# A change to a kernel

A Trainium2 kernel in raw Bass. Each change is traced through the code before it is run; then its result is given, and at the end why.

## The inputs

From the reference program:

~~~python
D_MODEL = 1024
BATCH = 1
SEQ = 256
DEPTH = 1
PLE_DIM = 256
EPS = 1e-6
GLA_HEADS = 4
GLA_DK = D_MODEL // 2 // GLA_HEADS
GLA_DV = D_MODEL // GLA_HEADS
GLA_RANK = 16
GLA_TAU = 16.0
GLA_CHUNK = 64
GLA_QK_W = GLA_HEADS * GLA_DK
GLA_V_W = GLA_HEADS * GLA_DV
ATT_GROUPS = ((128, 1), (512, 4), (2048, 16))
ATT_HEADS_PER_GROUP = 4
ATT_HEAD_DIM = 128
N_ATT_GROUPS = len(ATT_GROUPS)
N_ATT_HEADS = N_ATT_GROUPS * ATT_HEADS_PER_GROUP
ATT_W = ATT_HEADS_PER_GROUP * ATT_HEAD_DIM
ATT_BLOCK = 128
REL_BUCKETS = 32
REL_MAX_DIST = 2048
D_FF = 4 * D_MODEL
NEG_INF = -1e30
SPLIT_SIZES = (GLA_QK_W, GLA_QK_W, GLA_V_W, GLA_V_W, GLA_RANK,
               N_ATT_GROUPS * 3 * ATT_W, 2 * D_MODEL)
IN_COLS = sum(SPLIT_SIZES)
DEPTH_2 = 2
CHUNK = 64
N_MIXERS = 2
N_CONV_LAYERS = (DEPTH_2 + 1) // 2
N_MLA_LAYERS = DEPTH_2 // 2
D_FF_2 = 2816
FFN_RES_WEIGHT = 0.5
CONV_WIDTH = 31
N_HEADS = 8
QK_NOPE = 128
QK_ROPE = 64
V_HEAD = 128
Q_LORA = 512
KV_LORA = 256
Q_BLOCK = 128
def setup_inputs(seed=0):
    out = dict(first_inputs(seed))
    for name, value in second_inputs(seed + 1).items():
        if name != "x":
            out[name + "_2"] = value
    return out
def setup_inputs(seed=0):
    import zlib
    import numpy as np
    out = dict(_drawn_inputs(seed))
    spreads = {}
    factors = {'ln1': 3.483,
     'b_a': 3.555,
     'gla_gn': 7.559,
     'ln2': 3.054,
     'ln3': 54.508,
     'ffn_norm1_2': 5.117,
     'mix_norm_2': 4.343,
     'ffn_norm2_2': 5.973,
     'conv_norm_2': 4.15,
     'mla_q_norm_2': 8.0,
     'mla_kv_norm_2': 8.0,
     'final_norm_2': 8.084}
    for name, (base, spread) in spreads.items():
        noise = np.random.default_rng([zlib.crc32(name.encode()), seed]).standard_normal(out[name].shape)
        drawn = base * np.exp(spread * noise) if base else spread * noise
        out[name] = __import__('jax').numpy.asarray(drawn.astype(out[name].dtype))
    for name, factor in factors.items():
        out[name] = (out[name] * factor).astype(out[name].dtype)
    return out
~~~

## The kernel

This version passes the check below. Parts that the changes do not touch are left out, as marked.

~~~python
from contextlib import ExitStack
import numpy as np
import concourse.bass as bass
from concourse import mybir
F32 = mybir.dt.float32
F32R = mybir.dt.float32r
I32 = mybir.dt.int32
ACT = mybir.ActivationFunctionType
ALU = mybir.AluOpType
AX_X = mybir.AxisListType.X
P = 128
D = 1024
T = 256
NT = T // P
NC = D // P
EPS = 1e-6
W = 256
RAW = 4
RING = 8
# ... lines 20 to 22 left out
GLA_H, GLA_DK, GLA_DV, GLA_RANK, GLA_CHUNK = 4, 128, 256, 16, 64
GLA_QK, GLA_V = GLA_H * GLA_DK, GLA_H * GLA_DV
ATT_GROUPS = ((128, 1), (512, 4), (2048, 16))
ATT_G, ATT_H, HD = 3, 4, 128
ATT_W = ATT_H * HD
# ... lines 28 to 30 left out
CONV_W = 31
MLA_H, NOPE, ROPE, VH, Q_LORA, KV_LORA = 8, 128, 64, 128, 512, 256
MLA_CHUNK = 64
ROPE_THETA = 10000.0
# ... lines 35 to 41 stand in the diff
GAINS = (("ln1", 8), ("ln2", 8), ("ln3", 8), ("gla_gn", 8), ("ln_f", 8), ("ffn_norm1_2", 16),
         ("mix_norm_2", 16), ("ffn_norm2_2", 16), ("conv_norm_2", 8), ("mla_q_norm_2", 4),
         ("mla_kv_norm_2", 2), ("final_norm_2", 8))
GAIN_AT, _n = {}, 0
for _name, _c in GAINS:
    GAIN_AT[_name] = _n
# ... lines 48 to 74 left out
def lin(const, coeff, i):
    return const if i is None or coeff == 0 else i * coeff + const
class Phase:
    def __init__(self, name, src, groups, kns, moving, evac, layout="F", width=W, loop=None):
        self.name, self.src, self.groups, self.kns = name, src, groups, kns
        self.moving, self.evac, self.layout, self.width, self.loop = moving, evac, layout, width, loop
        self.k0 = [sum(kns[:j]) for j in range(len(kns))]
    def segments(self):
# ... lines 83 to 85 left out
        first, per, turns = self.loop
# ... lines 87 to 89 left out
    def block(self, g, j):
        return self.block0 + g * len(self.kns) + j
def program(nc, a, out):
    with ExitStack() as ctx:
        def sb(name, shape, dt=F32):
            return ctx.enter_context(nc.sbuf_tensor(name, shape, dt))
        def sem(name):
            return ctx.enter_context(nc.semaphore(name))
        guard = nc.sbuf_tensor("plain", [P, 64, T], F32)
        plain = guard.__enter__()
        guard.__exit__(None, None, None)
        parts = sb("parts", [P, 32, 2, T], F32R)
        raw = sb("raw", [P, RAW, 4, W])
# ... lines 103 to 109 stand in the diff
        t2, gated = work[:, 0:2, :], work[:, 2:4, :]
        sq = sb("sq", [P, 2, 2, T])
        acc = sb("acc", [P, 2, T])
        root = sb("root", [P, T])
        rstd = sb("rstd", [P, T])
        rstd2 = sb("rstd2", [P, T])
        root_tok = sb("root_tok", [P, NT])
        rstd_tok = sb("rstd_tok", [P, NT])
        ident = sb("ident", [P, P])
        ones = sb("ones", [P, P])
# ... lines 120 to 126 stand in the diff
        sin = sb("sin", [P, T])
        consts = sb("consts", [P, 2])
        blast = sb("blast", [P, 16])
        sbias = sb("sbias", [P, 2, ATT_G, T])
        logit = sb("logit", [P, 9 * P])
        probT = work[:, :, :].rearrange("p a b -> p (a b)")[:, 0:9 * P]
        wa2 = sbias[0:GLA_RANK + 1, 1, 0:2, :].rearrange("p a b -> p (a b)")
# ... lines 134 to 140 stand in the diff
        bias_dram = nc.dram_tensor("bias_rows", (ATT_G, ATT_H, BIAS_N), F32, kind="Internal").ap()
        ps = ctx.enter_context(nc.psum_tensor("ps", [P, 2, 2, 512], F32))
        misc = ctx.enter_context(nc.psum_tensor("misc", [P, 4, 512], F32))
        misc_flat = misc[:, :, :].rearrange("p a b -> p (a b)")
        def units(u, n=1):
            return plain[:, u:u + n, :]
        def flat(u, n=1):
            return plain[:, u:u + n, :].rearrange("p a b -> p (a b)")
        def bcast(ap, n):
            return ap.unsqueeze(1).to_broadcast([P, n, ap.shape[-1]])
        relout = flat(56, 5)[0:ATT_H, 0:ATT_G * BIAS_N]
        def rows(ap):
            return ap.rearrange("(k p) n -> p k n", p=P)
# ... lines 154 to 159 stand in the diff
        def wide(ap, at, n):
            v = rows(ap)
            return lambda g, k, m: [(0, n, v[:, k:k + m, at:at + n])]
# ... lines 163 to 167 left out
        K8 = [4, 4]
# ... lines 169 to 172 left out
        def from_parts(c):
            return lambda k: parts[:, c + k, :, :]
        phases = []
        def add(*args, **kw):
            phases.append(Phase(*args, **kw))
# ... lines 178 to 182 left out
        for g in (2, 0, 1):
            at, u = COL_ATT + g * 3 * ATT_W, 24 + 12 * g
# ... lines 185 to 196 left out
        def ffn(w, i, nxt):
            add(f"{w}_up{i}", pair_cols(a[f"{w}_w1_2"][i], a[f"{w}_w3_2"][i]), 2 * FF2 // W, K8, from_xa,
                ("swiglu",), loop=(2, 4, 4))
            add(f"{w}_down{i}", cols(a[f"{w}_w2_2"][i]), 4, K22, from_parts(0), ("resid", 0.5, nxt))
        gn = GAIN_AT
# ... lines 202 to 208 stand in the diff
        add("mla_a", cols(w_a), 3, K8, from_xa, ("keep_sq", 0))
        krows = rows(w_a)[:, :, Q_LORA + KV_LORA:]
# ... lines 211 to 220 left out
        by = {p.name: p for p in phases}
# ... lines 222 to 241 left out
        after = {"w_out": "mlp1", "mlp2": "w_pg", "pw2": "ffn2_up0", "ffn1_down0": "pw1", "ffn2_down0": "ffn1_up1",
                 "ffn1_down1": "mla_a", "w_o": "ffn2_up1"}
        norms, pairs, sums = {}, {}, 0
        for name, n in (("w_in", 4), ("mlp1", 4), ("w_pg", 4), ("ln_f", 4), ("ffn1_up0", 4), ("pw1", 4), ("conv", 4),
                        ("ffn2_up0", 4), ("ffn1_up1", 4), ("mla_a", 4), ("cq", 2), ("ckv", 1), ("ffn2_up1", 4),
                        ("final", 4)):
# ... lines 248 to 253 stand in the diff
                   "ffn2_up0": "ffn2_up0", "ffn1_up1": "ffn1_up1", "mla_a": "mla_a", "ffn2_up1": "ffn2_up1",
# ... lines 255 to 262 stand in the diff
            n, at = ng * P, par * 3 * P
            return (logit[:, at:at + n], logit[:, at + n:at + 3 * n], probT[:, at:at + n],
                    probT[:, at + n:at + 3 * n], stat[:, 8 * par:8 * par + 6])
# ... lines 266 to 273 left out
        s_rows = sem("s_rows")
        s_setup = sem("s_setup")
        s_x = sem("s_x")
        s_p = sem("s_p")
        s_rel = sem("s_rel")
# ... lines 279 to 291 stand in the diff
        gate_out = sem("gate_out")
        new_x = sem("new_x")
        squared = sem("squared")
        summed = sem("summed")
        norm_sum = sem("norm_sum")
        norm_root = sem("norm_root")
        norm_read = sem("norm_read")
        kept = sem("kept")
        const_ready = sem("const_ready")
        dve = sem("dve")
        actq = sem("actq")
        pool = sem("pool")
        s_pe = sem("s_pe")
        s_dv = sem("s_dv")
        s_ac = sem("s_ac")
# ... lines 307 to 334 left out
        def pe_did(e, n):
            e.wait_ge(s_pe, order["pe"][n])
# ... lines 337 to 342 left out
        block = ctx.enter_context(nc.Block())
        @block.sync
        def _(sp):
            at = 0
            for name, n in GAINS:
                v = a[name]
                v = v if len(v.shape) == 1 else v.rearrange("a n -> (a n)")
                sp.dma_start(gain_rows[at:at + n, :], v.rearrange("(c p) -> c p", p=P)).then_inc(s_rows, 16)
# ... lines 351 to 353 left out
            sp.dma_start(ropec[:, :], a["rope_c"]).then_inc(s_setup, 16)
            sp.dma_start(posi, a["positions_2"][0].partition_broadcast(P)).then_inc(s_setup, 16)
            sp.dma_start(onehot, a["bias_c"].rearrange("b g j -> b (g j)")).then_inc(s_setup, 16)
            sp.dma_start(relrow[0:REL_BUCKETS, :], a["rel_bias"]).then_inc(s_setup, 16)
            sp.dma_start(wa2[0:GLA_RANK, :], a["w_a2"][0]).then_inc(s_setup, 16)
            sp.dma_start(wa2[GLA_RANK:GLA_RANK + 1, :], a["b_a"]).then_inc(s_setup, 16)
            def load(p, g, j, s0, i, per):
                if s0 >= RAW:
                    sp.wait_ge(lo_done, lin(s0 - RAW + 1, RING, i))
                kn = p.kns[j]
                if p.evac[0] in ("swiglu", "glu"):
                    where = (lin(g // 2, per // 2, i), g % 2)
                else:
# ... lines 367 to 382 stand in the diff
                        for g in groups:
                            for j in range(len(p.kns)):
                                load(p, g, j, p.block(g, j), None, 0)
# ... lines 386 to 391 left out
            sp.dma_start(out[0].rearrange("(t p) n -> p t n", p=P),
                         flat(0, 8).rearrange("p (t n) -> p t n", t=NT)).then_inc(s_out, 16)
            sp.wait_ge(s_out, 16)
# ... lines 395 to 399 left out
        def _(pe):
            mm = nc.tensor.matmul
            def product_group(p, g, i, per, first):
                bank = (p.group0 + g) % 2
                if p.group0 + g >= 2:
                    pe.wait_ge(val_done, lin(p.group0 + g - 1, per, i))
                nk = sum(p.kns)
                for j, kn in enumerate(p.kns):
                    s = p.block(g, j)
                    slot = s % RING
                    pe.wait_ge(lo_done, lin(s + 1, RING if i is not None else 0, i))
                    for kk in range(kn):
                        k = p.k0[j] + kk
                        if first:
                            pe.wait_ge(ready, p.ready + k + 1)
# ... lines 415 to 433 stand in the diff
                if norms[name] >= 1:
                    pe.wait_ge(norm_root, norms[name])
                for c in range(2):
                    last = mm(misc[:, 3, 0:T], ones[:, :], acc[:, c, :], start=(c == 0), stop=(c == 1),
                              skip_group_check=True)
                if token:
                    for t in range(NT):
                        for c in range(2):
                            last = mm(misc[:, 3, T + t:T + t + 1], acc[:, c, t * P:(t + 1) * P], ones[:, 0:1],
                                      start=False, stop=(c == 1), skip_group_check=True)
                last.then_inc(norm_sum, 1)
            def transpose_to(dst, src, n=P):
                return nc.tensor.transpose(dst, src, ident[0:n, 0:n])
            pe.wait_ge(const_ready, 1)
            pe.wait_ge(s_rows, 16 * len(GAINS))
            transpose_to(ps[:, 0, 0, 0:GAIN_N], gain_rows, GAIN_N).then_inc(s_pe, 1)
# ... lines 450 to 531 left out
            def attend(name, step, ng, qk, value, bias, masked=0, par=0):
# ... lines 533 to 552 left out
                if step == "pv":
                    ac_did(pe, f"{name}.pT")
                    o = misc[:, 3, 0:T] if ng > 1 else ps[:, 0, par, 0:T]
                    for g in range(ng):
                        mm(o[:, 0:P], value(g, 0), p0[:, g * P:(g + 1) * P], start=(g == 0), stop=False,
                           skip_group_check=True)
# ... lines 559 to 564 left out
            def att_head(h, step):
                if step == "qk":
                    pe.wait_ge(s_bias[h % 2], 16 * (h // 2 + 1))
                    if h == 0:
                        pe.wait_ge(kept, by["att_v1"].kept0 + 2)
# ... lines 570 to 575 left out
            def conv_pair(i):
                pe.wait_ge(s_shift[i % 2], SHIFTS * (i // 2 + 1))
                pe.wait_ge(conv_w_ready, 5 if i < 2 else NC)
                for c in range(2):
# ... lines 580 to 586 stand in the diff
                if step == "qk" and h == 0:
                    dv_did(pe, "rope_k")
# ... lines 589 to 596 left out
            for p in phases:
                for groups, turns in p.segments():
# ... lines 599 to 603 left out
                    for g in groups:
# ... lines 605 to 613 left out
                        if p.name == "w_pg" and g == 2:
                            pe.wait_ge(s_p, 16)
                            for k in range(2):
                                for t in range(NT):
                                    last = transpose_to(misc[:, 0, k * T + t * P:k * T + (t + 1) * P],
# ... lines 619 to 627 stand in the diff
                if p.name == "hr":
                    gla_step(4)
                if p.name == "att_q2":
                    gla_step(5)
# ... lines 632 to 639 stand in the diff
                if p.name == "ukv_v":
                    pe.wait_ge(kept, by["ukv_v"].kept0 + 4)
# ... lines 642 to 646 left out
                    mm(misc[:, 2, 0:T], ropec[:, 1:1 + P], plain[:, 6, :], start=True, stop=True).then_inc(s_pe, 1)
# ... lines 648 to 662 left out
        def _(act):
            act_fn = nc.scalar.activation
            mine = [0]
            def step(ins):
                mine[0] += 1
                ins.then_inc(actq, 1)
                act.wait_ge(actq, mine[0])
            sides = [0]
            def settle():
                sides[0] += 1
                act.wait_ge(s_ac, sides[0])
            def round_block(p, g, j, s0, i):
                slot, kn = s0 % RING, p.kns[j]
                act.wait_ge(raw_landed[s0 % RAW], lin(landed[s0], 16 * RING // RAW, i))
                if s0 >= RING:
                    act.wait_ge(used, lin(s0 - RING + 1, RING, i))
                nc.scalar.copy(wsplit[:, slot, 0:kn, 0, 0:p.width], raw[:, s0 % RAW, 0:kn, 0:p.width]
                               ).then_inc(hi_done, 1)
            def ahead(p, g, j, i):
                s = p.block(g, j) + ROUND_AHEAD
                if i is None:
                    if s < len(blocks):
                        round_block(*locate(s), s, None)
# ... lines 686 to 701 stand in the diff
            def norm_step(name, features=D, token=False):
                n = norms[name]
# ... lines 704 to 717 stand in the diff
                    act_fn(units(p.evac[2] + 2 * g, 2), t1[:, :, :], p.evac[1]).then_inc(gate_out, 1)
                if kind in ("swiglu", "glu") and g % 2 == 0:
                    n = p.gate0 + g // 2
                    act.wait_ge(gate_in, lin(n + 1, per // 2, i))
# ... lines 722 to 727 left out
            def gla_step(k):
                if k == 0:
                    dv_did(act, "abs")
                    step(act_fn(flat(28, 4), flat(28, 4), ACT.Exp, scale=-1.0))
                    nc.scalar.activation(flat(28, 4), flat(28, 4), ACT.Ln, bias=1.0).then_inc(s_ac, 1)
                    settle()
                if k == 1:
                    dv_did(act, "b")
                    act_fn(flat(40, 4), flat(36, 4), ACT.Exp)
                    act_fn(flat(44, 4), flat(36, 4), ACT.Exp, scale=-1.0).then_inc(s_ac, 1)
# ... lines 738 to 777 left out
            act_fn(cos[:, :], rstd[:, :], ACT.Sin, scale=-0.5, bias=consts[:, 1:2]).then_inc(s_ac, 1)
            settle()
            for p in phases:
                for groups, turns in p.segments():
# ... lines 782 to 788 left out
                    for g in groups:
# ... lines 790 to 796 left out
                            attend(f"att{g // 2 - 1 if g else 3}", ATT_G, "pT")
                        evacuate(p, g, None, 0)
# ... lines 799 to 805 stand in the diff
                    gla_step(5)
                if p.name == "w_pp":
                    norm_step("ln_f")
                    for c in range(4):
# ... lines 810 to 820 stand in the diff
                    norm_step("ckv", KV_LORA, token=True)
                if p.name == "ukv_v":
# ... lines 823 to 828 left out
        @block.vector
        def _(v):
            vec = nc.vector
# ... lines 832 to 837 stand in the diff
                v.wait_ge(dve, lin(mine[0], loop[1], loop[0]))
            def done(name, ins):
                ins.then_inc(s_dv, 1)
                v.wait_ge(s_dv, order["dv"][name])
            def keep(p, g, ins):
                ins.then_inc(kept, 1)
                v.wait_ge(kept, p.kept0 + g + 1)
            def rest_block(p, g, j, s0, i):
                slot, kn = s0 % RING, p.kns[j]
                v.wait_ge(hi_done, lin(s0 + 1, RING, i))
                TT(wsplit[:, slot, 0:kn, 1, 0:p.width], raw[:, s0 % RAW, 0:kn, 0:p.width],
                   wsplit[:, slot, 0:kn, 0, 0:p.width].bitcast(F32), ALU.subtract).then_inc(lo_done, 1)
# ... lines 850 to 857 left out
            def split_gained(dst, src, at, n):
                for c in range(n):
                    ins = TS(dst[:, c, 0, :], src[:, c, :], gain[:, at + c:at + c + 1], None, ALU.mult)
                step(ins)
# ... lines 862 to 916 stand in the diff
                            v.wait_ge(s_shift[g // 2 % 2], SHIFTS)
# ... lines 918 to 936 stand in the diff
                if kind == "resid":
                    xs = x[:, 2 * g:2 * g + 2, :]
# ... lines 939 to 959 stand in the diff
                    pe_did(v, "z")
                    done("z", vec.tensor_copy(flat(24, 4), misc_flat[:, 0:1024]))
                    done("abs", STT(flat(28, 4), flat(24, 4), -1.0, flat(24, 4), ALU.mult, ALU.max))
# ... lines 963 to 1027 left out
            done("gain", vec.tensor_copy(gain[:, :], ps[:, 0, 0, 0:GAIN_N]))
# ... lines 1029 to 1058 left out
            for p in phases:
# ... lines 1060 to 1062 left out
                if p.name == "pw1":
                    v.wait_ge(used, p.block0)
                    vec.memset(upad[:, :, :, CONV_W - 1 + T:UPAD], 0.0)
# ... lines 1066 to 1073 stand in the diff
                                for j in range(len(p.kns)):
                                    ahead(p, g, j, i)
# ... lines 1076 to 1081 stand in the diff
                        for j in range(len(p.kns)):
                            ahead(p, g, j, None)
                        if g == 0 and p.name in norm_at:
                            norm_step(norm_at[p.name], token=p.name == "ha")
                        if p.name == "w_pg" and g == 2:
                            pe_did(v, "pT")
                            done("ple_free", vec.tensor_copy(units(44, 2), misc[:, 0, :].rearrange(
                                "p (k t) -> p k t", k=2)))
# ... lines 1090 to 1102 stand in the diff
                            h = g // 2 - 1 if g else 3
                            attend(f"att{h}", ATT_G, "o", plain[:, 60 + h, :])
# ... lines 1105 to 1110 left out
                if p.name == "w_pp":
                    norm_step("ln_f")
                    for c in range(4):
                        xs = x[:, 2 * c:2 * c + 2, :]
                        step(TT(t2[:, :, :], xs, bcast(rstd[:, :], 2), ALU.mult))
                        at = GAIN_AT["ln_f"] + 2 * c
# ... lines 1117 to 1136 stand in the diff
                if p.name == "mla_kr":
                    norm_step("cq")
                    split_gained(parts[:, 4:8, :, :], units(0, 4), GAIN_AT["mla_q_norm_2"], 4)
# ... lines 1140 to 1143 left out
                if p.name == "ukv_v":
                    for n in range(2):
# ... lines 1146 to 1150 left out
                        ins = TT(q, q, t1[:, :, :], ALU.add)
# ... lines 1152 to 1177 left out
        def _(pl):
            gp = nc.gpsimd
            mine = [0]
            def step(ins):
                mine[0] += 1
                ins.then_inc(pool, 1)
                pl.wait_ge(pool, mine[0])
# ... lines 1185 to 1188 left out
            step(gp.affine_select(out=flip[:, :], in_=flip[:, :], compare_op=ALU.not_equal, fill=1.0,
                                  base=1 - P, pattern=[[1, P]], channel_multiplier=1))
# ... lines 1191 to 1199 left out
            for q in range(4):
                step(gp.affine_select(out=quad[:, :], in_=quad[:, :], compare_op=ALU.not_equal, fill=1.0,
# ... lines 1202 to 1209 stand in the diff
                if name == "mlp1":
                    dv_did(pl, "rel")
                    pl.dma_start(bias_dram.rearrange("g h j -> h g j"), relout.rearrange("h (g j) -> h g j", g=ATT_G)
                                 ).then_inc(s_rel, 16)
                    pl.wait_ge(s_rel, 16)
                    pe_did(pl, "z")
                    for h in range(ATT_H):
                        if h >= 2:
                            dv_did(pl, f"att{h - 2}.max")
                        src = bass.AP(bias_dram.tensor, h * BIAS_N,
                                      [[1, P], [ATT_H * BIAS_N, ATT_G], [1, T]])
                        pl.dma_start(sbias[:, h % 2, :, :], src).then_inc(s_bias[h % 2], 16)
# ... lines 1222 to 1233 stand in the diff
                        conv_weights(c)
                if name == "conv":
                    pl.wait_ge(used, by["pw1"].block0)
                    for c in range(5, NC):
                        conv_weights(c)
                if name == "ln_f":
                    pl.wait_ge(used, by["w_pg"].block0)
                    pl.dma_start(plain[:, 40:42, :], a["p"][0, 0].rearrange("(t p) n -> p t n", p=P)
                                 ).then_inc(s_p, 16)
                if norms[name] >= 1:
                    pl.wait_ge(norm_sum, norms[name])
# ... lines 1245 to 1251 stand in the diff
                        gp.tensor_tensor(acc[:, :, :], acc[:, :, :], sq[:, q % 2, :, :], ALU.add).then_inc(summed, 1)
TWO_PI = 6.283185307179586
# ... lines 1254 to 1262 left out
def kernel(**inputs):
# ... lines 1264 to 1272 left out
    for name, arr in given.items():
        arrays[f"in_{name}_dram"] = arr
        args[name] = nc.dram_tensor(f"in_{name}_dram", arr.shape, _mybir.dt.from_np(arr.dtype),
                                    kind="ExternalInput").ap()
# ... lines 1277 to 1280 left out
~~~

## The check

Each version is built for the chip and then run in the instruction-level simulator with its race detector on. The run must end, and the outputs must be finite and agree with the reference within bounds. A version can fail by a data race, a semaphore race, a deadlock, NaN or inf, wrong values, a read of memory that it has not written, or a refusal by the build. The simulator fills memory that was never written with NaN and refuses most reads of bytes that still belong to an earlier tile.

## Change 1, to the kernel above

~~~diff
--- before.py
+++ after.py
@@ -35,7 +35,7 @@
 BIAS_N = 384
 UPAD = T + CONV_W + 1
 SHIFTED = T + 4 * 7
-SHIFTS = 16 * 16
+SHIFTS = 4 * 16
 COL_HA = 2 * GLA_QK + 2 * GLA_V
 COL_ATT = COL_HA + GLA_RANK
 COL_GATE = COL_ATT + ATT_G * 3 * ATT_W
@@ -103,7 +103,6 @@
         wsplit = sb("wsplit", [P, RING, 4, 2, W], F32R)
         xa = sb("xa", [P, NC, 2, T], F32R)
         x = sb("x", [P, NC, T])
-        lohalf = sb("lohalf", [P, 2, 2, T])
         val = sb("val", [P, 2, T])
         t1 = sb("t1", [P, 2, T])
         work = sb("work", [P, 5, T])
@@ -120,7 +119,7 @@
         tri = sb("tri", [P, P])
         flip = sb("flip", [P, P])
         gain = sb("gain", [P, GAIN_N])
-        taps = sb("taps", [P, 2 * P])
+        taps = sb("taps", [P, 4 * 64])
         quad = sb("quad", [P, 32])
         ropec = sb("ropec", [P, 1 + P])
         cos = sb("cos", [P, T])
@@ -134,7 +133,8 @@
         ha = sbias[0:32, 1, 2, :]
         stat = sb("stat", [P, 16])
         gain_rows = logit[0:GAIN_N, 0:P]
-        dw_rows = sbias[:, 0, 0, :]
+        dw_rows = sbias[:, 0, 0:2, :].rearrange("p a b -> p (a b)")
+        conv_gain = sb("conv_gain", [P, NC])
         relrow = t1[0:REL_BUCKETS + 1, 0, 0:ATT_G * ATT_H]
         onehot = probT[0:REL_BUCKETS + 1, :]
         posi = t1[:, 1, :].bitcast(I32)
@@ -154,6 +154,9 @@
         def cols(ap, at=0, width=W):
             v = rows(ap)
             return lambda g, k, n: [(0, width, v[:, k:k + n, bass.ds(g * width + at, width)])]
+        def cols_of_tiles(ap):
+            v = ap.rearrange("(k j q) n -> q j k n", j=32, q=4)
+            return lambda g, k, n: [(q, W, v[q, :, k:k + n, bass.ds(g * W, W)]) for q in range(4)]
         def pair_cols(a1, a2):
             v = rows(a1), rows(a2)
             return lambda g, k, n: [(0, W, v[g[1]][:, k:k + n, bass.ds(g[0] * W, W)])]
@@ -202,7 +205,7 @@
         ffn("ffn1", 0, gn["mix_norm_2"])
         pw1 = a["conv_w_pw1_2"][0]
         add("pw1", pair_cols(pw1[:, D:2 * D], pw1[:, 0:D]), 8, K8, from_xa, ("glu",))
-        add("pw2", cols(a["conv_w_pw2_2"][0]), 4, K8, from_parts(16), ("resid", 1.0, gn["ffn_norm2_2"]))
+        add("pw2", cols_of_tiles(a["conv_w_pw2_2"][0]), 4, K8, from_parts(16), ("resid", 1.0, gn["ffn_norm2_2"]))
         ffn("ffn2", 0, gn["ffn_norm1_2"] + 8)
         ffn("ffn1", 1, gn["mix_norm_2"] + 8)
         w_a = a["mla_w_a_2"][0]
@@ -248,6 +251,8 @@
             norms[name] = len(norms)
             pairs[name] = (sums, n)
             sums += n
+        def at_new_x(name):
+            return pairs[name][0] - (4 if pairs[name][0] > pairs["conv"][0] else 0)
         pair_of = {"w_out": "mlp1", "mlp2": "w_pg", "w_pp": "ln_f", "ffn1_down0": "pw1", "pw2": "ffn2_up0",
                    "ffn2_down0": "ffn1_up1", "ffn1_down1": "mla_a", "w_o": "ffn2_up1", "ffn2_down1": "final"}
         norm_at = {"gla_q": "w_in", "mlp1": "mlp1", "w_pg": "w_pg", "ffn1_up0": "ffn1_up0", "pw1": "pw1",
@@ -255,8 +260,9 @@
                    "ha": "w_in"}
         del norm_at["gla_q"]
         upad = flat(8, 5)[:, 0:4 * UPAD].rearrange("p (s c t) -> p s c t", s=2, c=2)
+        conv_ss = ps[:, 0, 0, T:2 * T]
         def shifted(i):
-            return flat(13 + 9 * (i % 2), 9)[:, 0:8 * SHIFTED].rearrange("p (c q t) -> p c q t", c=2, q=4)
+            return flat(13 + 9 * (i % 2), 9)[:, 0:8 * SHIFTED].rearrange("p (q c t) -> p q c t", q=4, c=2)
         def conv_w(c):
             return flat(44 + 4 * c if c < 5 else 31 + 4 * (c - 5), 4).rearrange("p (m q n) -> p m q n", m=8, q=4)
         def softmax_places(ng, par):
@@ -279,13 +285,13 @@
         s_bias = [sem(f"s_bias{b}") for b in range(2)]
         s_out = sem("s_out")
         s_dw = sem("s_dw")
+        s_gain = sem("s_gain")
         s_shift = [sem(f"s_shift{b}") for b in range(2)]
         conv_w_ready = sem("conv_w_ready")
         raw_landed = [sem(f"raw_landed{i}") for i in range(RAW)]
         hi_done = sem("hi_done")
         lo_done = sem("lo_done")
         used = sem("used")
-        lohalf_done = sem("lohalf_done")
         val_done = sem("val_done")
         ready = sem("ready")
         gate_in = sem("gate_in")
@@ -367,16 +373,16 @@
                     where = lin(g, per, i)
                 pieces = p.src(where, p.k0[j], kn)
                 for c, n, src in pieces:
-                    sp.dma_start(raw[:, s0 % RAW, 0:kn, c:c + n], src).then_inc(raw_landed[s0 % RAW], 16)
-                if p.name in ("pw1", "pw2") and (s0 - by["pw1"].block0) % 4 == 2 and s0 >= by["pw1"].block0 + 10:
-                    n = (s0 - by["pw1"].block0 - 10) // 4
+                    dst = raw[32 * c:32 * c + 32, s0 % RAW, 0:kn, :] if p.name == "pw2" else raw[:, s0 % RAW, 0:kn, c:c + n]
+                    sp.dma_start(dst, src).then_inc(raw_landed[s0 % RAW], 16)
+                n = (s0 - by["pw1"].block0 - 11) // 4
+                if p.name in ("pw1", "pw2") and n >= 0 and s0 == by["pw1"].block0 + 11 + 4 * n:
                     dv_did(sp, f"glu{n}")
                     if n >= 2:
                         pe_did(sp, f"conv{n - 2}")
                     for h in range(4):
-                        for q in range(4):
-                            sp.dma_start(shifted(n)[32 * h:32 * h + 32, :, q, :],
-                                         upad[32 * q:32 * q + 32, n % 2, :, h:h + SHIFTED]).then_inc(s_shift[n % 2], 16)
+                        sp.dma_start(shifted(n)[32 * h:32 * h + 32, :, :, :],
+                                     upad[:, n % 2, :, h:h + SHIFTED]).then_inc(s_shift[n % 2], 16)
             for p in phases:
                 for groups, turns in p.segments():
                     if turns is None:
@@ -415,19 +421,29 @@
                         mov = p.moving(k)
                         wboth = wsplit[:, slot, kk, :, :]
                         for c in range(p.width // P):
-                            o = ps[:, bank, c, :]
+                            o = ps[:, bank, c, 0:T]
                             st, en = k == 0, k == nk - 1
                             if p.layout == "F":
-                                mm(o, wboth[:, 0, c * P:(c + 1) * P], mov.rearrange("p h t -> p (h t)"),
-                                   start=st, stop=False, skip_group_check=True)
-                                last = mm(o[:, T:2 * T], wboth[:, 1, c * P:(c + 1) * P], mov[:, 0, :],
-                                          start=False, stop=en, skip_group_check=True)
+                                terms = [(wboth[:, w, c * P:(c + 1) * P], mov[:, m, :]) for w, m in
+                                         ((0, 0), (0, 1), (1, 0))]
                             else:
-                                mm(o, mov[:, 0, c * P:(c + 1) * P], wboth.rearrange("p h n -> p (h n)"),
-                                   start=st, stop=False, skip_group_check=True)
-                                last = mm(o[:, T:2 * T], mov[:, 1, c * P:(c + 1) * P], wboth[:, 0, :],
-                                          start=False, stop=en, skip_group_check=True)
+                                terms = [(mov[:, m, c * P:(c + 1) * P], wboth[:, w, :]) for w, m in
+                                         ((0, 0), (1, 0), (0, 1))]
+                            for n, (still, moves) in enumerate(terms):
+                                last = mm(o, still, moves, start=st and n == 0, stop=en and n == 2,
+                                          skip_group_check=True)
                     last.then_inc(used, 1)
+            def conv_sum(early):
+                q = pairs["conv"][0]
+                if early:
+                    pe.wait_ge(summed, q + 3)
+                else:
+                    pe.wait_ge(squared, q + 4)
+                for c in range(2):
+                    last = mm(conv_ss, ones[:, :], acc[:, c, :] if early else sq[:, (q + 3) % 2, c, :],
+                              start=early and c == 0, stop=not early and c == 1, skip_group_check=True)
+                if not early:
+                    last.then_inc(norm_sum, 1)
             def norm_sum_step(name, width=2, token=False):
                 q, n = pairs[name]
                 pe.wait_ge(summed, q + n)
@@ -580,7 +596,7 @@
                     for m in range(8):
                         for q in range(4):
                             last = mm(misc[32 * q:32 * q + 32, i, c * T:(c + 1) * T], conv_w(2 * i + c)[:, m, q, :],
-                                      shifted(i)[:, c, q, 4 * m:4 * m + T], start=(m == 0), stop=(m == 7),
+                                      shifted(i)[:, q, c, 4 * m:4 * m + T], start=(m == 0), stop=(m == 7),
                                       skip_group_check=True)
                 last.then_inc(s_pe, 1)
             def mla_head(h, step):
@@ -619,9 +635,9 @@
                                                         plain[:, 40 + t, k * P:(k + 1) * P])
                             last.then_inc(s_pe, 1)
                         if p.name == "w_pg" and g == 3:
-                            pe.wait_ge(s_dw, 16 * 16)
-                            for h in range(2):
-                                last = transpose_to(misc[:, 1, h * P:(h + 1) * P], dw_rows[:, h * P:(h + 1) * P])
+                            pe.wait_ge(s_dw, 16 * 4)
+                            for q in range(4):
+                                last = transpose_to(misc[:, 1, q * 64:(q + 1) * 64], dw_rows[0:64, q::4], 64)
                             last.then_inc(s_pe, 1)
                         if p.name == "pw1" and g in (3, 5, 7):
                             conv_pair(g // 2 - 1)
@@ -632,8 +648,9 @@
                 if p.name == "w_pp":
                     norm_sum_step("ln_f")
                 if p.name == "pw1":
+                    conv_sum(True)
                     conv_pair(3)
-                    norm_sum_step("conv")
+                    conv_sum(False)
                 if p.name == "mla_kr":
                     norm_sum_step("cq")
                     norm_sum_step("ckv", token=True)
@@ -686,16 +703,12 @@
                 else:
                     o = g * len(p.kns) + j + ROUND_AHEAD
                     round_block(p, o // len(p.kns), o % len(p.kns), s, i)
-            def take_lohalf(p, g, i, per):
-                G = p.group0 + g
-                nch = p.width // P
-                act.wait_ge(used, lin(p.block(g, len(p.kns) - 1) + 1, RING if i is not None else 0, i))
-                if G >= 2:
-                    act.wait_ge(val_done, lin(G - 1, per, i))
-                nc.scalar.copy(lohalf[:, G % 2, 0:nch, :], ps[:, G % 2, 0:nch, T:2 * T]).then_inc(lohalf_done, 1)
             def square_pair(name, c, src):
                 q = pairs[name][0] + c
-                act.wait_ge(new_x, q + 1)
+                if name == "conv":
+                    pe_did(act, f"conv{c}")
+                else:
+                    act.wait_ge(new_x, at_new_x(name) + c + 1)
                 if q >= 2:
                     act.wait_ge(summed, q - 1)
                 act_fn(sq[:, q % 2, :, :], src, ACT.Square).then_inc(squared, 1)
@@ -704,14 +717,13 @@
                 act.wait_ge(norm_sum, n + 1)
                 if n >= 1:
                     act.wait_ge(norm_read, n)
-                last = act_fn(root[:, :], misc[:, 3, 0:T], ACT.Sqrt, bias=consts[:, 0:1], scale=1.0 / features)
+                last = act_fn(root[:, :], conv_ss if name == "conv" else misc[:, 3, 0:T], ACT.Sqrt, bias=consts[:, 0:1], scale=1.0 / features)
                 if token:
                     last = act_fn(root_tok[:, :], misc[:, 3, T:T + NT], ACT.Sqrt, bias=consts[:, 0:1],
                                   scale=1.0 / features)
                 last.then_inc(norm_root, 1)
             def evacuate(p, g, i, per):
                 kind = p.evac[0]
-                take_lohalf(p, g, i, per)
                 if kind == "func":
                     n = p.gate0 + g
                     act.wait_ge(gate_in, n + 1)
@@ -799,7 +811,7 @@
                         if p.name == "hr":
                             gla_step(g)
                         if p.name == "pw1" and g in (4, 6):
-                            square_pair("conv", g // 2 - 2, units(g - 4, 2))
+                            square_pair("conv", g // 2 - 2, misc[:, g // 2 - 2, :].rearrange("p (k t) -> p k t", k=2))
                 if p.name == "hr":
                     gla_step(4)
                 if p.name == "att_q2":
@@ -810,11 +822,14 @@
                         square_pair("ffn1_up0", c, x[:, 2 * c:2 * c + 2, :])
                 if p.name == "pw1":
                     for c in (2, 3):
-                        square_pair("conv", c, units(2 * c, 2))
+                        square_pair("conv", c, misc[:, c, :].rearrange("p (k t) -> p k t", k=2))
                     norm_step("conv")
                     for i in range(4):
                         dv_did(act, f"convn{i}")
-                        act_fn(units(2 * i, 2), units(2 * i, 2), ACT.Silu).then_inc(s_ac, 1)
+                        act.wait_ge(s_gain, 16 * 4)
+                        for c in (2 * i, 2 * i + 1):
+                            last = act_fn(plain[:, c, :], plain[:, c, :], ACT.Silu, scale=conv_gain[:, c:c + 1])
+                        last.then_inc(s_ac, 1)
                         settle()
                 if p.name == "mla_kr":
                     norm_step("cq", Q_LORA)
@@ -832,6 +847,7 @@
             TT, TS, STT = vec.tensor_tensor, vec.tensor_scalar, vec.scalar_tensor_tensor
             mine = [0]
             loop = [None, 0]
+            halves = [0, 0]
             def step(ins):
                 mine[0] += 1
                 ins.then_inc(dve, 1)
@@ -862,55 +878,65 @@
                 for c in range(n):
                     STT(dst[:, c, 1, :], src[:, c, :], gain[:, at + c:at + c + 1], dst[:, c, 0, :].bitcast(F32),
                         ALU.mult, ALU.subtract).then_inc(ready, 1)
+                halves[0] += n
+            def after_split():
+                if halves[0]:
+                    v.wait_ge(ready, lin(halves[0], halves[1], loop[0]))
             def split(dst, src, n):
                 step(vec.tensor_copy(dst[:, :, 0, :], src))
                 TT(dst[:, :, 1, :], src, dst[:, :, 0, :].bitcast(F32), ALU.subtract).then_inc(ready, n)
+                halves[0] += n
             def norm_step(name, dst=rstd, token=False):
                 v.wait_ge(norm_root, norms[name] + 1)
                 if token:
                     step(vec.reciprocal(rstd_tok[:, :], root_tok[:, :]))
                 vec.reciprocal(dst[:, :], root[:, :]).then_inc(norm_read, 1)
                 v.wait_ge(norm_read, norms[name] + 1)
-            def total(p, g, i, per, nparts=P):
-                G, nch = p.group0 + g, p.width // P
-                v.wait_ge(lohalf_done, lin(G + 1, per, i))
-                TT(val[0:nparts, 0:nch, :], ps[0:nparts, G % 2, 0:nch, 0:T], lohalf[0:nparts, G % 2, 0:nch, :],
-                   ALU.add).then_inc(val_done, 1)
-                v.wait_ge(val_done, lin(G + 1, per, i))
             def evacuate(p, g, i, per):
-                kind, nch = p.evac[0], p.width // P
+                kind, nch, G = p.evac[0], p.width // P, p.group0 + g
                 r2 = bcast(rstd[:, :], nch)
-                total(p, g, i, per, GLA_RANK if kind == "ha" else P)
+                total = ps[:, G % 2, 0:nch, 0:T]
+                def taken():
+                    v.sem_inc(val_done, 1)
+                v.wait_ge(used, lin(p.block(g, len(p.kns) - 1) + 1, RING if i is not None else 0, i))
+                after_split()
                 if kind == "ha":
-                    keep(p, g, TT(ha[0:GLA_RANK, :], val[0:GLA_RANK, 0, :], rstd[0:GLA_RANK, :], ALU.mult))
+                    keep(p, g, TT(ha[0:GLA_RANK, :], total[0:GLA_RANK, 0, :], rstd[0:GLA_RANK, :], ALU.mult))
+                    taken()
                 if kind == "keep":
                     r = rstd2 if p.name in ("ukv_nope",) else rstd
                     scale = p.evac[2] if len(p.evac) > 2 else 1.0
-                    keep(p, g, STT(units(p.evac[1] + 2 * g, nch), val[:, 0:nch, :], scale, bcast(r[:, :], nch),
+                    keep(p, g, STT(units(p.evac[1] + 2 * g, nch), total, scale, bcast(r[:, :], nch),
                                    ALU.mult, ALU.mult))
+                    taken()
                 if kind == "keep_sq":
                     name, c = ("cq" if g < 2 else "ckv"), g % 2
-                    TT(units(2 * g, 2), val[:, :, :], r2, ALU.mult).then_inc(new_x, 1)
-                    v.wait_ge(new_x, pairs[name][0] + c + 1)
+                    TT(units(2 * g, 2), total, r2, ALU.mult).then_inc(new_x, 1)
+                    v.wait_ge(new_x, at_new_x(name) + c + 1)
+                    taken()
                 if kind == "keep_tok":
                     for t in range(NT):
-                        ins = TS(plain[:, p.evac[1] + 2 * g + t, :], val[:, t, :], rstd_tok[:, t:t + 1], None, ALU.mult)
+                        ins = TS(plain[:, p.evac[1] + 2 * g + t, :], total[:, t, :], rstd_tok[:, t:t + 1], None, ALU.mult)
                     keep(p, g, ins)
+                    taken()
                 if kind == "func":
                     n = p.gate0 + g
                     if n >= 1:
                         v.wait_ge(gate_out, n)
-                    TT(t1[:, :, :], val[:, :, :], r2, ALU.mult).then_inc(gate_in, 1)
+                    TT(t1[:, :, :], total, r2, ALU.mult).then_inc(gate_in, 1)
                     v.wait_ge(gate_in, n + 1)
+                    taken()
                 if kind in ("swiglu", "glu") and g % 2 == 0:
                     n = p.gate0 + g // 2
                     v.wait_ge(gate_out, lin(n, per // 2, i))
-                    TT(t1[:, :, :], val[:, :, :], r2, ALU.mult).then_inc(gate_in, 1)
+                    TT(t1[:, :, :], total, r2, ALU.mult).then_inc(gate_in, 1)
                     v.wait_ge(gate_in, lin(n + 1, per // 2, i))
+                    taken()
                 if kind in ("swiglu", "glu") and g % 2 == 1:
                     n, c = p.gate0 + g // 2, lin(g - 1, per, i)
                     if kind == "glu":
-                        step(TT(t2[:, :, :], val[:, :, :], r2, ALU.mult))
+                        step(TT(t2[:, :, :], total, r2, ALU.mult))
+                        taken()
                     v.wait_ge(gate_out, lin(n + 1, per // 2, i))
                     if kind == "glu":
                         if g >= 5:
@@ -918,19 +944,24 @@
                         done(f"glu{g // 2}", TT(upad[:, g // 2 % 2, :, CONV_W - 1:CONV_W - 1 + T], t2[:, :, :],
                                                 gated[:, :, :], ALU.mult))
                     else:
-                        step(TT(t2[:, :, :], val[:, :, :], gated[:, :, :], ALU.mult))
+                        step(TT(t2[:, :, :], total, gated[:, :, :], ALU.mult))
+                        taken()
                         split(parts[:, bass.ds(c, 2), :, :], t2[:, :, :], 2)
                 if kind == "relu2":
                     c = lin(2 * g, 2 * per, i)
-                    step(STT(t2[:, :, :], val[:, :, :], 0.0, val[:, :, :], ALU.max, ALU.mult))
+                    step(TS(val[:, :, :], total, 0.0, None, ALU.max))
+                    taken()
+                    step(TT(t2[:, :, :], val[:, :, :], val[:, :, :], ALU.mult))
                     split(parts[:, bass.ds(c, 2), :, :], t2[:, :, :], 2)
                 if kind == "times":
                     v.wait_ge(gate_out, by["gates"].gate0 + 8)
                     u = p.evac[1] + 2 * g
-                    step(TT(units(u, 2), val[:, :, :], units(u, 2), ALU.mult))
+                    step(TT(units(u, 2), total, units(u, 2), ALU.mult))
+                    taken()
                 if kind == "mix":
                     u, w = p.evac[1] + 2 * g, p.evac[2] + 2 * g
-                    step(TT(t2[:, :, :], val[:, :, :], units(w, 2), ALU.mult))
+                    step(TT(t2[:, :, :], total, units(w, 2), ALU.mult))
+                    taken()
                     step(TT(t2[:, :, :], t2[:, :, :], units(u, 2), ALU.add))
                     c = (8 if g < 2 else 24) + 2 * g
                     split(parts[:, c:c + 2, :, :], t2[:, :, :], 2)
@@ -939,21 +970,23 @@
                     if p.name == "mlp2" or "_down" in p.name:
                         if g == 0 and p.name == "mlp2":
                             step(TT(rstd[:, :], rstd[:, :], rstd[:, :], ALU.mult))
-                        step(TT(val[:, :, :], val[:, :, :], r2, ALU.mult))
-                    STT(xs, val[:, :, :], p.evac[1], xs, ALU.mult, ALU.add).then_inc(new_x, 1)
-                    v.wait_ge(new_x, pairs[pair_of[p.name]][0] + g + 1)
+                        step(TT(val[:, :, :], total, r2, ALU.mult))
+                        taken()
+                        STT(xs, val[:, :, :], p.evac[1], xs, ALU.mult, ALU.add).then_inc(new_x, 1)
+                        v.wait_ge(new_x, at_new_x(pair_of[p.name]) + g + 1)
+                    else:
+                        STT(xs, total, p.evac[1], xs, ALU.mult, ALU.add).then_inc(new_x, 1)
+                        v.wait_ge(new_x, at_new_x(pair_of[p.name]) + g + 1)
+                        taken()
                     if p.evac[2] is not None:
                         split_gained(xa[:, 2 * g:2 * g + 2, :, :], xs, p.evac[2] + 2 * g, 2)
                 if kind == "ple":
                     v.wait_ge(gate_out, by["w_pg"].gate0 + 4)
                     xs = x[:, 2 * g:2 * g + 2, :]
-                    step(TT(t2[:, :, :], val[:, :, :], units(2 * g, 2), ALU.mult))
+                    step(TT(t2[:, :, :], total, units(2 * g, 2), ALU.mult))
+                    taken()
                     TT(xs, xs, t2[:, :, :], ALU.add).then_inc(new_x, 1)
-                    v.wait_ge(new_x, pairs[pair_of[p.name]][0] + g + 1)
-            def conv_out(i):
-                pe_did(v, f"conv{i}")
-                vec.tensor_copy(units(2 * i, 2), misc[:, i, :].rearrange("p (k t) -> p k t", k=2)).then_inc(new_x, 1)
-                v.wait_ge(new_x, pairs["conv"][0] + i + 1)
+                    v.wait_ge(new_x, at_new_x(pair_of[p.name]) + g + 1)
             def gla_step(k):
                 b3 = flat(36, 4).rearrange("p (h c t) -> p h c t", h=GLA_H, c=4)
                 if k == 0:
@@ -1066,8 +1099,9 @@
                     step(vec.memset(upad[:, :, :, 0:CONV_W - 1], 0.0))
                 for groups, turns in p.segments():
                     if turns is not None:
-                        base = mine[0]
-                        per_turn = {"relu2": 2 * 4, "swiglu": 2 * 2}[p.evac[0]]
+                        base, split0 = mine[0], halves[0]
+                        halves[1] = {"relu2": 8, "swiglu": 4}[p.evac[0]]
+                        per_turn = {"relu2": 3 * 4, "swiglu": 2 * 2}[p.evac[0]]
                         with v.Fori(0, turns) as i:
                             loop[:] = [i, per_turn]
                             for g in groups:
@@ -1076,6 +1110,8 @@
                                 evacuate(p, g, i, len(groups))
                         assert mine[0] - base == per_turn, (mine[0] - base, per_turn)
                         mine[0] = base + per_turn * turns
+                        assert halves[0] - split0 == halves[1]
+                        halves[:] = [split0 + halves[1] * turns, 0]
                         loop[:] = [None, 0]
                         continue
                     for g in groups:
@@ -1090,13 +1126,11 @@
                             split(parts[:, 16:18, :, :], units(44, 2), 2)
                         if p.name == "w_pg" and g == 3:
                             pe_did(v, "tapsT")
-                            done("taps", vec.tensor_copy(taps[:, :], misc[:, 1, 0:2 * P]))
+                            done("taps", vec.tensor_copy(taps[:, :], misc[:, 1, 0:4 * 64]))
                         if p.name == "gates" and g % 2 == 1:
                             attend(f"att{g // 2}", ATT_G, "max")
                             attend(f"att{g // 2}", ATT_G, "norm")
                         evacuate(p, g, None, 0)
-                        if p.name == "pw1" and g in (4, 6):
-                            conv_out(g // 2 - 2)
                         if p.name == "hr":
                             gla_step(g)
                         if (p.name == "gates" and g % 2 == 0 and g) or (p.name == "y_gla" and g == 0):
@@ -1117,20 +1151,15 @@
                         TS(x[:, 2 * c, :], t2[:, 0, :], gain[:, at:at + 1], None, ALU.mult)
                         TS(x[:, 2 * c + 1, :], t2[:, 1, :], gain[:, at + 1:at + 2], None, ALU.mult
                            ).then_inc(new_x, 1)
-                        v.wait_ge(new_x, pairs["ffn1_up0"][0] + c + 1)
+                        v.wait_ge(new_x, at_new_x("ffn1_up0") + c + 1)
                         split_gained(xa[:, 2 * c:2 * c + 2, :, :], xs, GAIN_AT["ffn_norm1_2"] + 2 * c, 2)
                     done("lnf", vec.tensor_copy(stat[:, 6:7], consts[:, 0:1]))
                 if p.name == "pw1":
-                    conv_out(2)
-                    conv_out(3)
                     norm_step("conv")
                     for i in range(5):
                         if i < 4:
-                            for c in (2 * i, 2 * i + 1):
-                                at = GAIN_AT["conv_norm_2"] + c
-                                ins = STT(plain[:, c, :], plain[:, c, :], gain[:, at:at + 1], rstd[:, :],
-                                          ALU.mult, ALU.mult)
-                            done(f"convn{i}", ins)
+                            done(f"convn{i}", TT(units(2 * i, 2), misc[:, i, :].rearrange("p (k t) -> p k t", k=2),
+                                                 bcast(rstd[:, :], 2), ALU.mult))
                         if i:
                             ac_did(v, f"conv{i - 1}")
                             split(parts[:, 14 + 2 * i:16 + 2 * i, :, :], units(2 * i - 2, 2), 2)
@@ -1202,8 +1231,8 @@
                                       base=-32 * q, pattern=[[-1, 32]], channel_multiplier=1))
             gp.memset(ones[:, :], 1.0).then_inc(const_ready, 1)
             def conv_weights(c):
-                tq = taps[:, c // 4 * P:(c // 4 + 1) * P].rearrange("p (m g) -> p m g", m=8)
-                tq = tq[:, :, 4 * (c % 4):4 * (c % 4) + 4].unsqueeze(3).to_broadcast([P, 8, 4, 32])
+                tq = taps[:, :].rearrange("p (q m k) -> p m q k", q=4, m=8)[:, :, :, c]
+                tq = tq.unsqueeze(3).to_broadcast([P, 8, 4, 32])
                 gp.tensor_tensor(conv_w(c), quad[:, :].unsqueeze(1).unsqueeze(1).to_broadcast([P, 8, 4, 32]), tq,
                                  ALU.mult).then_inc(conv_w_ready, 1)
             for name, (q0, n) in pairs.items():
@@ -1222,12 +1251,14 @@
                 if name == "w_pg":
                     pe_did(pl, "att3.qk")
                     step(gp.memset(dw_rows, 0.0))
-                    dw = a["conv_w_dw_2"][0].rearrange("j (h g c) -> h g j c", h=2, c=32)
-                    for h in range(2):
-                        for m in range(8):
-                            nt = min(4, CONV_W - 4 * m)
-                            pl.dma_start(dw_rows[16 * m:16 * m + 16, h * P:h * P + 32 * nt].rearrange(
-                                "g (j c) -> g j c", j=nt), dw[h, :, 4 * m:4 * m + nt, :]).then_inc(s_dw, 16)
+                    dw = a["conv_w_dw_2"][0]
+                    for t in range(4):
+                        rows_t = 64 if t < 3 else 56
+                        pl.dma_start(dw_rows[0:rows_t, t * P:(t + 1) * P],
+                                     dw[t::4, :].rearrange("m (k c) -> m k c", c=P)).then_inc(s_dw, 16)
+                    at = GAIN_AT["conv_norm_2"]
+                    for q in range(4):
+                        pl.dma_start(conv_gain[32 * q:32 * q + 32, :], gain[q::4, at:at + NC]).then_inc(s_gain, 16)
                 if name == "pw1":
                     dv_did(pl, "taps")
                     for c in range(5):
@@ -1245,7 +1276,10 @@
                 for c in range(n):
                     q = q0 + c
                     pl.wait_ge(squared, q + 1)
-                    if c == 0:
+                    if name == "conv" and c == 3:
+                        pl.wait_ge(norm_sum, norms[name] + 1)
+                        pl.sem_inc(summed, 1)
+                    elif c == 0:
                         gp.tensor_copy(acc[:, :, :], sq[:, q % 2, :, :]).then_inc(summed, 1)
                     else:
                         pl.wait_ge(summed, q)
~~~

### Trace

**Step 1. The diff, hunk by hunk.**
- `SHIFTS` 256 to 64: target of `s_shift`.
- `lohalf`, `take_lohalf` and `lohalf_done` go. DVE reads `ps` directly as `total`, and `val_done` becomes a sequencer `sem_inc`.
- `taps` is viewed as (q m k). `dw_rows` becomes [P,512] over `sbias[:,0,0:2]`. `conv_gain` [P,8] is new.
- `cols_of_tiles`: pw2 weights arrive in four DMAs, rows permuted.
- `at_new_x`: `new_x` targets without conv's four increments.
- `conv_ss = ps[:,0,0,T:2T]`: new home of the conv norm sum. `shifted` changes to q-major.
- SP: trigger moves from block 10+4n to 11+4n; four DMAs per pair.
- PE: three matmuls per k into `ps[...,0:T]`; `conv_sum`; four tap transposes.
- ACT: squares read `misc`; Silu takes `scale=conv_gain`.
- DVE: `after_split`, `halves`, loop counts; `conv_out` removed.
- Pool: new tap DMAs, `s_gain`, a special case for conv c=3.

**Step 2. Products.** Do three terms give the old sum? F terms (0,0),(0,1),(1,0) are hi·hi, hi·lo, lo·hi, the same three products formerly split over columns 0:T and T:2T. `start=st and n == 0` marks only the first matmul of each bank and c, and the later terms have no start. By the Trainium skill's PSUM page they add where the bits are set. The sum now forms in PSUM.

**Step 3. Freeing the bank.** Is `taken()` ever issued before the read has completed? `ha`, `keep` and `keep_tok` go through `keep`, which waits `kept`. `keep_sq` waits `new_x`, and `func` and even `glu`/`swiglu` wait `gate_in`. Odd ones, `relu2`, `times`, `mix` and `ple` go through `step`, which waits `dve`. In `resid`, one branch uses `step` and the other waits `new_x`. Each group gives one increment, so PE's `val_done >= G-1` keeps its meaning. Since ACT no longer reads `ps` in `evacuate`, no read is left uncovered there.

**Step 4. PSUM operands.** `total` appears once per instruction. `relu2` writes max into SBUF `val` and squares that, so no VectorE instruction has two PSUM tensors.

**Step 5. Loop counts.** relu2: three steps per group (TS, TT, the copy inside `split`), four groups, 12, equal to `3 * 4`. swiglu: two steps on each of two odd groups, 4. `halves`: 2×4 = 8 and 2×2 = 4. On trip 0 the wait is the base plus earlier splits; on trip i it adds 8i or 4i; afterwards `split0 + halves[1] * turns`. Every counted half has an increment of `ready`, so `after_split` cannot wait for more than arrives.

**Step 6. Conv layout.** The shift DMA sends `upad` partition 4j+q in order to [j][q], so `shifted[32h+j,q,c,t] = upad[4j+q,c,t+h]`. Element counts match: 128·2·284 and 32·4·2·284. `dw_rows[8m+k, 128t+c'] = dw[4m+t,128k+c']`; `q::4` picks c' = 4j+q, 128 columns, and the transpose gives partition 32t+j, column 64q+8m+k. `conv_weights` selects k=c. Output partition 32q+n is channel 4n+q. `cols_of_tiles` puts row 128k+4j+q on partition 32q+j, and `conv_gain` takes `gain[q::4]`. All four agree. For t=3 there are 7 taps, 56 rows, and the memset covers rows 56 to 63 under a `step` wait.

Both new DMAs have operands of equal size but different shape ([32,4,2,284] against [128,2,284]; [64,128] against [8,8,128]). Whether the builder demands equal shapes is not printed; the skill does not say.

**Step 7. DMA counts.** `s_shift`: 4×16 = 64 per pair, and conv_pair(2) waits 128. DVE at g=5 and 7 waits 64, the first pair in each half. `s_dw` 64, `s_gain` 64: both full totals. pw2 raises `raw_landed` by 64 per block. `landed` is computed in lines left out, though the load loop already iterates over pieces.

**Step 8. The later trigger.** Triggers fall at blocks 11, 15, 19, 23, and 23 is the last pw2 block. Can SP reach it? Load 23 waits `lo_done >= 20`, which includes pw2 block 3 (relative index 19). At g=7 DVE's `ahead` covers up to 15 plus its distance, so that distance must be at least 4, or glu3's shift never starts. The DVE `ahead` body and the constant are left out. From the other side, a distance up to 8 fits. This remains open.

**Step 9. new_x and summed.** Conv's pairs no longer raise `new_x`; names after conv subtract 4, so the printed waits match. Square c=3 waits `summed >= q0+2`, which frees its `sq` slot. PE's early sum waits q0+3; the late one waits `squared >= q0+4`. Pool then waits `norm_sum` before adding the fourth `summed`, so `sq` and `acc` are not overwritten early. No cycle: PE's late sum does not need that increment.

**Step 10. conv_ss and its bank.** Does another matmul spoil it between early and late? Only `conv_pair(3)` intervenes, in `misc[3]`. pw2 needs `ready` from splits after the Sqrt has read `conv_ss`. Accumulation holds.

Can DVE be reading bank `ps[0,0]` when the early sum writes it? Group 6 is ordered: ACT waits its `gate_in` before squaring, and `summed` follows the squares. Group 7's read raises only `dve` and `val_done`, neither of which the early sum waits for. If `group0` of pw1 is odd, group 7 sits in bank 0; that number is left out. The columns are disjoint (0:T against T:2T). In time, `conv_pair` is the last statement of the `for g` body, so group 7's product precedes 64 conv matmuls, an ACT square and a Pool add before the early sum, while DVE reads group 7 once `used` arrives. Overlap is remote, but no semaphore closes it if the parity is odd.

**Step 11. Remaining reads.** convn reads `misc` after `norm_step`, which follows every square. Silu waits both `convn` and `s_gain`. `gain` is written at setup, long before Pool's att3 wait. The `dw_rows` memset now covers two rows of `sbias` half 0; att2, its last user, precedes `att3.qk` in head order.

**Step 12. Weighing.** Arithmetic, layouts, loop counts and semaphore totals all agree. The riskiest new access is the early write of `conv_ss` beside group 7's read: different columns, and 64 matmuls away in time. Group 6 is closed by `gate_in`. A bank conflict ranks first among possible faults, then a builder refusal of unequal DMA shapes, then the SP distance. None is certain on the printed lines, so the forecast is a pass with moderate confidence.

Verdict before the run: it passes the check (chance of passing: 60 in 100).

### Result

The version failed with a data race.

~~~text
PsumBankConflict: PSUM bank conflict (core 0): PE WRITE(ps) and the earlier DVE READ(ps) both use PSUM bank 0, partitions 0-31, and nothing orders them: the earlier instruction is DVE instruction #683 and engine PE is only synchronized with DVE instructions through #680.
Prior Instruction I-15799 : DVE TensorTensor wait:S[ready]>=116 out=[dt.float32@work_set:[[1280, 128], [1, 512]]] in=[dt.float32@ps_set:[[2048, 128], [512, 2], [1, 256]], dt.float32@rstd_set:[[256, 128], [0, 2], [1, 256]]] op=AluOpType.mult  update:S[dve]++1
Current Instruction I-7680 :  PE Matmult wait:S[summed]>=27 out=[dt.float32@ps_set+256:[[2048, 128], [1, 256]]] in=[dt.float32@acc_set:[[512, 128], [1, 256]], dt.float32@ones_set:[[128, 128], [1, 128]]] start_tensor_calc=True stop_tensor_calc=False tile_size=(128, 128) tile_position=(0, 0) 
~~~

## Trying a fix

Step 10 found this. DVE #683 is group 7's `total` read (`S[dve]++`); `ps_set+256` with `summed` >= 27 is the early sum into `conv_ss`. PE knows DVE only through #680. PE must wait for group 7's `taken()`: `val_done` at `group0 + 8`, before either early matmul.

~~~diff
--- before.py
+++ after.py
@@ -437,4 +437,5 @@
                 q = pairs["conv"][0]
                 if early:
+                    pe.wait_ge(val_done, by["pw1"].group0 + 8)
                     pe.wait_ge(summed, q + 3)
                 else:
~~~

`taken()` for group 7 follows the `dve` wait on its read, so the new wait orders that read before both sums. DVE raises it before it waits for `gate_out` or `s_shift`, and nothing there needs the early sum, so no cycle arises. Later `val_done` increments need PE's pw2 products, which come after the wait. The remaining risk is a hidden fault, chiefly the SP trigger at block 23, whose rounding distance is not printed. Chance of passing: 85 in 100.

The patched version passed the check.

The run confirms that the `val_done` wait orders group 7's read and hides no second fault here; the patched version was not run on a chip. It cures the fault, giving up only an early sum beside that read. The try's "PE must wait for group 7's `taken()`" is too strict: `conv_sum(True)` placed after `conv_pair(3)` would follow the read through `s_shift`, which SP starts after `glu3`. That placement was not run.

## Why change 1 failed

The deciding rule is on the Trainium skill's PSUM page: two engines in one bank and quadrant collide even at disjoint columns, and the hardware does not arbitrate. Before the change the conv norm summed into `misc[:, 3, 0:T]`, a bank no product group uses, after `summed` had covered all four pairs. A chip is exposed whenever the two overlap in time (not run).

The trace in hindsight. Step 10 found the very pair and condition, "no semaphore closes it if the parity is odd", then let it go as "Overlap is remote". Step 12 repeated "different columns, and 64 matmuls away in time" as reassurance. Distance in time is no ordering, and disjoint columns do not avoid a collision on the PSUM page.

The parity was treated as unknown because the number is left out, but the printed sizes point to it. `ha` has `GLA_RANK` = 16 columns and so one group. The other widths before pw1 likely come to even counts at `W = 256`: 512 and 1024 columns give 2 and 4, `2 * FF2 // W` with the input's 2816 gives 22, and the gates give 8. An odd `group0` puts group 7 in bank 0, as the message bears out.

Step 3's count of one `val_done` increment per group, each after its read, is what the repair rests on. Step 8's open question about the shift trigger was not met before the failure; the patched version keeps those lines and passes.

To carry over. When a change places a new access in a PSUM bank that another engine also uses, find every access of the other engine to the same bank and quadrant and demand an order between each of them and the new one. Where product groups alternate through the bank, that includes the read of the last group, whose bank follows from the group counts. Disjoint columns and distance in the instruction stream do not stand in for it.
